# A change to a kernel

A Trainium2 kernel in raw Bass. Each change is traced through the code before it is run; then its result is given, and at the end why.

## The inputs

From the reference program:

~~~python
D_MODEL = 1024
BATCH = 1
SEQ = 512
DEPTH = 2
DEC_BATCH = 1
DEC_SEQ = 64
PAST_LEN = 128
CHUNK = 64
LEFT_CHUNKS = 8
BAND_PAST = LEFT_CHUNKS * CHUNK
BAND = BAND_PAST + CHUNK
N_HEADS = 16
HEAD_DIM = D_MODEL // N_HEADS
REL_CLIP = 128
N_REL = 2 * REL_CLIP + 1
CONV_WIDTH = 31
CONV_STATE = CONV_WIDTH - 1
N_GROUPS = 4
EXPERTS_PER_GROUP = 8
N_EXPERTS = N_GROUPS * EXPERTS_PER_GROUP
TOP_K_IN_GROUP = 2
D_EXPERT = D_MODEL // 4
N_MIXERS = 2
N_ATTN_LAYERS = (DEPTH + 1) // 2
N_CONV_LAYERS = DEPTH // 2
RMS_EPS = 1e-6
LN_EPS = 1e-5
KV_KEEP = min(BAND_PAST, PAST_LEN)
kernel_name = 'streaming_chunkattn_conformerconv_hmoe'
_drawn_inputs = setup_inputs
def setup_inputs(seed: int = 0) -> dict:
    key = jax.random.key(seed)
    ks = jax.random.split(key, 26)
    f32 = jnp.float32
    D = D_MODEL
    A, C, L = N_ATTN_LAYERS, N_CONV_LAYERS, DEPTH
    def nrm(k, shape, scale):
        return jax.random.normal(k, shape, f32) * scale
    return {
        'x_prompt': nrm(ks[0], (BATCH, SEQ, D), 1.0),
        'x_sample': nrm(ks[1], (DEC_BATCH, DEC_SEQ, D), 1.0),
        'cache_attn_k': nrm(ks[2], (A, DEC_BATCH, KV_KEEP, N_HEADS, HEAD_DIM), 1.0),
        'cache_attn_v': nrm(ks[3], (A, DEC_BATCH, KV_KEEP, N_HEADS, HEAD_DIM), 1.0),
        'cache_conv': nrm(ks[4], (C, DEC_BATCH, CONV_STATE, D), 0.5),
        'norm_mix': 1.0 + nrm(ks[5], (L, D), 0.05),
        'norm_ffn': 1.0 + nrm(ks[6], (L, D), 0.05),
        'norm_final': 1.0 + nrm(ks[7], (D,), 0.05),
        'w_qkv': nrm(ks[8], (A, D, 3 * D), D ** -0.5),
        'w_o': nrm(ks[9], (A, D, D), D ** -0.5),
        'rel_table': nrm(ks[10], (A, N_HEADS, N_REL), 0.5),
        'w_pw1': nrm(ks[11], (C, D, 2 * D), D ** -0.5),
        'b_pw1': nrm(ks[12], (C, 2 * D), 0.02),
        'w_dw': nrm(ks[13], (C, CONV_WIDTH, D), CONV_WIDTH ** -0.5),
        'b_dw': nrm(ks[14], (C, D), 0.02),
        'ln_g': 1.0 + nrm(ks[15], (C, D), 0.05),
        'ln_b': nrm(ks[16], (C, D), 0.02),
        'w_pw2': nrm(ks[17], (C, D, D), D ** -0.5),
        'b_pw2': nrm(ks[18], (C, D), 0.02),
        'w_group': nrm(ks[19], (L, D, N_GROUPS), D ** -0.5),
        'b_group': nrm(ks[20], (L, N_GROUPS), 0.01),
        'w_router': nrm(ks[21], (L, D, N_EXPERTS), D ** -0.5),
        'b_router': nrm(ks[22], (L, N_EXPERTS), 0.01),
        'w_gate': nrm(ks[23], (L, N_EXPERTS, D, D_EXPERT), D ** -0.5),
        'w_up': nrm(ks[24], (L, N_EXPERTS, D, D_EXPERT), D ** -0.5),
        'w_down': nrm(ks[25], (L, N_EXPERTS, D_EXPERT, D), D_EXPERT ** -0.5),
    }
def setup_inputs(seed=0):
    import zlib
    import numpy as np
    out = dict(_drawn_inputs(seed))
    spreads = {}
    factors = {'ln_b': 2.939}
    for name, (base, spread) in spreads.items():
        noise = np.random.default_rng([zlib.crc32(name.encode()), seed]).standard_normal(out[name].shape)
        drawn = base * np.exp(spread * noise) if base else spread * noise
        out[name] = __import__('jax').numpy.asarray(drawn.astype(out[name].dtype))
    for name, factor in factors.items():
        out[name] = (out[name] * factor).astype(out[name].dtype)
    return out
~~~

## The kernel

This version passes the check below. Parts that the changes do not touch are left out, as marked.

~~~python
from contextlib import ExitStack
import concourse.bass as bass
from concourse import mybir
F32 = mybir.dt.float32
I32 = mybir.dt.int32
ALU = mybir.AluOpType
ACT = mybir.ActivationFunctionType
AX = mybir.AxisListType
P = 128
TAPS_HALF = 64
BIG = 3.0e38
class Steps:
    def __init__(self, engine, sem):
        self.engine, self.sem, self.base, self.count = engine, sem, 0, 0
    def done(self, instruction):
        instruction.then_inc(self.sem, 1)
        self.count += 1
        self.engine.wait_ge(self.sem, self.base + self.count)
    def enter(self, turn, per_turn):
        self.base, self.start = turn * per_turn + self.count, self.count
        self.count = 0
    def leave(self, turns, per_turn):
        assert self.count == per_turn, self.count
        self.base, self.count = 0, self.start + turns * per_turn
def encoder(nc, x_prompt, x_sample, cache_attn_k, cache_attn_v, cache_conv,
# ... lines 26 to 29 left out
    SEQ, D = x_prompt.shape[1:]
    DEC = x_sample.shape[1]
    TOKENS = SEQ + DEC
    TILES = SEQ // P + 1
    rows = [P] * (TILES - 1) + [DEC]
    C = D // P
    KEEP, HEADS, HD = cache_attn_k.shape[2:]
    PAIRS = HEADS // 2
    NREL = rel_rev.shape[2]
    CHUNK = TAPS_HALF
    TAPS = w_dw.shape[1]
    STATE = TAPS - 1
    GROUPS = w_group.shape[2]
    EXPERTS = w_router.shape[2]
    PER_GROUP = EXPERTS // GROUPS
    FE = w_gate.shape[3]
    FC = FE // P
    LAYERS = w_gate.shape[0]
    HALF = D // 2
    CAP = P // 2
    EPAIRS = EXPERTS // 2
    MAXQ = (TOKENS - 1) // CAP
    OVER = 2 * ((2 * TOKENS // CAP + 1) // 2)
    OPAIRS = OVER // 2
    RC = GROUPS + EXPERTS
    assert HD == CHUNK == DEC and HEADS * HD == D and KEEP == P and C == 8 and FC == 2
    SCALE = float(HD) ** -0.5
    KCOLS = SEQ + KEEP + DEC
    WIN = 2 * P
    EXT = P - 1 + WIN
    SPAN = STATE + SEQ + STATE + DEC
    OUTS = SPAN - STATE
    UNITS = 2 * TILES
    with ExitStack() as ctx:
        def sb(name, shape, dt=F32):
            return ctx.enter_context(nc.sbuf_tensor(name, shape, dt))
        def sem(name):
            return ctx.enter_context(nc.semaphore(name))
        bank = [ctx.enter_context(nc.psum_tensor(f"bank{i}", [P, 512], F32)) for i in range(8)]
        bias_rows = nc.dram_tensor("bias_rows", [P, HEADS, EXT], F32).ap()
        SLOTS = (EXPERTS + OVER) * CAP
        x_sorted = nc.dram_tensor("x_sorted", [SLOTS, D], F32).ap()
        y_sorted = nc.dram_tensor("y_sorted", [SLOTS, D], F32).ap()
        x = sb("x", [P, TILES, D])
        xn_flat = sb("xn_flat", [P, TILES * D])
# ... lines 75 to 77 left out
        gain = sb("gain", [P, 2, D])
        ident = sb("ident", [P, P])
# ... lines 80 to 90 left out
        tok = sb("tok", [P, 24, TILES])
        down_iota = sb("down_iota", [P, EXPERTS])
        up_iota = sb("up_iota", [P, EXPERTS])
        qrow = sb("qrow", [P, MAXQ])
        qcmp = sb("qcmp", [P, TILES, EXPERTS])
        ecnt = sb("ecnt", [P, 6, EXPERTS])
# ... lines 97 to 102 stand in the diff
        up_i = sb("up_i", [P, OVER + EXPERTS], I32)
        slot = sb("slot", [P, 2, TILES], I32)
        gate_w = sb("gate_w", [P, 2, TILES])
        soft = sb("soft", [P, 3, 5])
        xn = xn_flat[:].rearrange("p (j d) -> p j d", j=TILES)
        xn_cp = xn_flat[:].rearrange("p (j c q) -> p j q c", j=TILES, c=C)
        xt = xt_flat[:, 0:C * TOKENS].rearrange("p (c t) -> p c t", c=C)
        yg = xt_flat[:].rearrange("p (j d) -> p j d", j=TILES)
        def cut(flat, sizes):
            out, at = [], 0
            for n in sizes:
                out.append(flat[:, at:at + n])
                at += n
            assert at <= flat.shape[1], (at, flat.shape)
            return out
        W3 = 3 * C * P
        part = cut(ring[:, 0, :], [W3, W3] + [2 * TOKENS, KCOLS, (TILES + 1) * P] * 2)
# ... lines 120 to 123 left out
        part = cut(ring[:, 1, :], [HEADS * WIN, C * D])
        bias_flat = part[0]
        bias = part[0].rearrange("p (h m) -> p h m", h=HEADS)
        wo_sb = part[1].rearrange("p (c n) -> p c n", c=C)
        part = cut(work[:], [5 * SEQ, 2 * SEQ, 2 * 2 * P, 2 * P, EXT + 1])
# ... lines 129 to 136 left out
        part = cut(work[:], [D, D, D, D, FE, FE, FE, D])
        xe = part[0:2]
        xte = [a.rearrange("p (c r) -> p c r", c=C) for a in part[2:4]]
        sg, hid, hts = part[4], part[5], part[6].rearrange("p (c r) -> p c r", c=FC)
        hid_cp = hid.rearrange("p (c q) -> p q c", c=FC)
        ysb = [part[7], gain[:, 1, :]]
        part = cut(work[:], [2 * C * P, 2 * C * P, SPAN, SPAN, TOKENS])
        wp = [part[s].rearrange("p (w c n) -> p w c n", w=2, c=C) for s in range(2)]
        u = part[2:4]
        sig = part[4]
        dw_flat = xn_flat[:, 0:C * TOKENS]
        dw = dw_flat.rearrange("p (c t) -> p c t", c=C)
# ... lines 149 to 161 stand in the diff
        ident0 = sem("ident0")
        rel_in = sem("rel_in"); rel_ext = sem("rel_ext"); rel_out = sem("rel_out"); bias_in = sem("bias_in")
        bias_masked = sem("bias_masked"); zeros_in = sem("zeros_in"); wo_in = sem("wo_in")
        squares = sem("squares"); meansq = sem("meansq"); rooted = sem("rooted"); normed = sem("normed")
        turned = sem("turned"); turn_ev_a = sem("turn_ev_a"); turn_ev_d = sem("turn_ev_d")
        dve_steps = sem("dve_steps"); act_steps = sem("act_steps"); pool_steps = sem("pool_steps")
        wa_in = [sem(f"wa_in{s}") for s in range(2)]; vc_in = [sem(f"vc_in{s}") for s in range(2)]
        q_mm = sem("q_mm"); k_mm = sem("k_mm"); small_mm = sem("small_mm"); v_mm = sem("v_mm"); v4_mm = sem("v4_mm")
        q_ev = sem("q_ev"); k_ev = sem("k_ev"); small_ev = sem("small_ev"); v_ev = sem("v_ev"); v4_ev = sem("v4_ev")
        score_mm = sem("score_mm"); score_free = sem("score_free"); maxed = sem("maxed"); exped = sem("exped")
        probs = sem("probs"); pt_mm = sem("pt_mm"); pt_ev = sem("pt_ev"); os_mm = sem("os_mm"); os_ev = sem("os_ev")
        op_mm = sem("op_mm"); op_ev = sem("op_ev"); krow_mm = sem("krow_mm"); krow_ev = sem("krow_ev")
        kv_out = [sem(f"kv_out{s}") for s in range(2)]
        proj_mm = sem("proj_mm"); proj_ev = sem("proj_ev")
        route_mm = sem("route_mm"); gates_max = sem("gates_max"); gates_exp = sem("gates_exp")
        second = sem("second"); second_exp = sem("second_exp"); picks = sem("picks"); ranks = sem("ranks")
        routed = sem("routed"); scattered = sem("scattered"); gathered = [sem(f"gathered{j}") for j in range(TILES)]
        combined = sem("combined")
        class ExpertSems:
            def __init__(self, tag, slots=2):
                two = lambda n: [sem(f"{tag}_{n}{s}") for s in range(slots)]
                self.y_free = sem(f"{tag}_y_free") if slots == 1 else None
                self.x_in, self.gu_in, self.dn_in, self.y_out = two("x_in"), two("gu_in"), two("dn_in"), two("y_out")
                (self.xt_mm, self.xt_ev_a, self.xt_ev_d, self.gu_mm, self.silu, self.hid, self.ht_mm, self.ht_ev,
                 self.dn_mm, self.y_ev_a, self.y_ev_d) = (
                    sem(f"{tag}_{n}") for n in ("xt_mm", "xt_ev_a", "xt_ev_d", "gu_mm", "silu", "hid", "ht_mm", "ht_ev",
                                                "dn_mm", "y_ev_a", "y_ev_d"))
        base = ExpertSems("ex")
        extras = [ExpertSems(f"ov{l}", 1) for l in range(LAYERS)]
        extra_end = sem("extra_end")
# ... lines 192 to 198 stand in the diff
        y_ready = sem("y_ready"); out_done = sem("out_done")
        dyn = bass.ds
        FREE = 1
        def norm_act(act, steps, n):
            for j in range(TILES):
                r = rows[j]
# ... lines 205 to 210 left out
        def norm_dve(dve, steps, n):
            dve.wait_ge(squares, TILES * (n + 1))
            nc.vector.tensor_scalar(ss[:, 1, :], ss[:, 0, :], 1.0 / D, 1e-6, ALU.mult, ALU.add).then_inc(meansq, 1)
# ... lines 214 to 217 left out
            for j in range(TILES):
# ... lines 219 to 223 left out
                nc.vector.scalar_tensor_tensor(out, src, ss[0:r, 2, j:j + 1], g, ALU.mult, ALU.mult).then_inc(normed, 1)
        def turn_pe(pe, n):
            for j in range(TILES):
                r = rows[j]
                pe.wait_ge(normed, TILES * n + j + 1)
                at = TILES * n + j
                if at >= 2:
                    pe.wait_ge(turn_ev_a, at - 1)
                    pe.wait_ge(turn_ev_d, at - 1)
# ... lines 233 to 237 left out
        def turn_copy(eng, copy, n, j, half, done):
            r, at = rows[j], TILES * n + j
# ... lines 240 to 261 left out
        def project_pe(pe, n, act_t, w):
            for j in range(TILES):
                for h in range(2):
                    at = 2 * TILES * n + 2 * j + h
# ... lines 266 to 272 left out
        def project_dve(dve, steps, n, bias_row):
            for j in range(TILES):
                for h in range(2):
                    at = 2 * TILES * n + 2 * j + h
# ... lines 277 to 408 left out
        def attn_act(act, steps):
            def query_copy(n, s):
                act.wait_ge(q_mm, n + 1)
                for h in range(2):
                    hd = slice(h * HD, (h + 1) * HD)
                    ins = nc.scalar.activation(qz[s][hd, h, 0:SEQ], bank[0][hd, :], ACT.Copy, scale=SCALE)
# ... lines 415 to 469 left out
        def attn_dve(dve, steps):
# ... lines 471 to 481 left out
            def add_bias(n, uu):
# ... lines 483 to 495 left out
                nc.vector.tensor_tensor(prob[0:q, b, far:nk], src[0:q, far:nk],
                                        bias_flat[0:q, dyn(hh * WIN + b0, near)], ALU.add).then_inc(score_free, 1)
# ... lines 498 to 500 left out
            def normalise(n, uu):
# ... lines 502 to 505 left out
                nc.vector.tensor_scalar(prob[0:q, b, 0:nk], prob[0:q, b, 0:nk], soft[0:q, 2, b:b + 1], None,
                                        ALU.mult).then_inc(probs, 1)
            def sample_copy(n):
                dve.wait_ge(os_mm, n + 1)
                nc.vector.tensor_copy(xn_flat[:, dyn(n * TOKENS + SEQ, DEC)], bank[2][:, 0:DEC]).then_inc(os_ev, 1)
            def prompt_copy(n):
                dve.wait_ge(op_mm, n + 1)
                nc.vector.tensor_copy(xn_flat[:, dyn(n * TOKENS, SEQ)], bank[7][:]).then_inc(op_ev, 1)
            def pair(n, s, k, more):
# ... lines 515 to 517 left out
                for uu in range(UNITS):
                    normalise(n, uu)
                    if uu + 2 < UNITS:
                        add_bias(n, uu + 2)
                    if uu == 3:
                        sample_copy(n)
                        if more:
                            key_copy(n + 1, s2)
                    if uu == 9 and more:
                        value_copy(n + 1, s2, k2)
# ... lines 528 to 534 stand in the diff
            dve.wait_ge(bias_masked, 1)
            key_copy(0, 0)
            value_copy(0, 0, 0)
            value4_copy(0, 0, 0)
            PER = 2 * UNITS
            with dve.Fori(0, PAIRS // 2 - 1) as it:
                steps.enter(it, PER)
# ... lines 542 to 548 left out
        def heads2d(a):
            return a.rearrange("t h d -> t (h d)")
        def attn_sync(sp):
            wq = w_qkv[0].rearrange("(p c) n -> p c n", c=C)
            def load(n, s):
                for w in range(3):
                    sp.dma_start(wa[s][:, w, :, :], wq[:, :, dyn(w * D + n * P, P)]).then_inc(wa_in[s], 16)
# ... lines 556 to 575 stand in the diff
                    sp.wait_ge(v4_mm, n + 1)
# ... lines 577 to 582 stand in the diff
                pool.wait_ge(v_ev, n + 1)
                pool.wait_ge(v4_ev, n + 1)
                for src, dst in ((k_rows[:, s, 0, :], kp_out[0, 0]), (vv[s][:, TILES - 2, :], vp_out[0, 0])):
# ... lines 586 to 594 stand in the diff
            pe.wait_ge(small_in, 64 * (l + 1))
            for j in range(TILES):
                for c in range(C):
                    mm = nc.tensor.matmul(bank[4][0:rows[j], j * RC:(j + 1) * RC], xt_tile(c, j), router_w[:, c, :],
                                          start=c == 0, stop=c == C - 1)
            mm.then_inc(route_mm, 1)
# ... lines 601 to 615 left out
        def router_dve(dve, steps, l):
# ... lines 617 to 648 left out
            V.tensor_tensor(picked[:], hot[:, 0, :, :], hot[:, 1, :, :], ALU.add).then_inc(picks, 1)
# ... lines 650 to 659 left out
            for q in range(MAXQ):
                do(V.tensor_scalar(ecnt[:, 2, :], ecnt[:, 0, :], float(CAP * (q + 1)), None, ALU.is_gt))
                do(V.tensor_tensor(ecnt[:, 1, :], ecnt[:, 1, :], ecnt[:, 2, :], ALU.add))
            do(V.memset(ecnt[:, 3, :], 0.0))
            do(V.tensor_tensor_scan(ecnt[:, 4, :], ecnt[:, 1, :], ecnt[:, 3, :], 0.0, ALU.add, ALU.add))
            do(V.tensor_tensor(ecnt[:, 5, :], ecnt[:, 4, :], ecnt[:, 1, :], ALU.subtract))
            do(V.tensor_tensor(ocmp[:], orow[:].unsqueeze(2).to_broadcast([P, OVER, EXPERTS]),
# ... lines 667 to 673 stand in the diff
                                 (8, over_tiles(up_iota[:])), (9, over_tiles(ecnt[:, 5, :]))):
                    do(V.tensor_tensor(qcmp[:], h, col, ALU.mult))
                    do(V.tensor_reduce(tok[:, out, :], qcmp[:], AX.X, ALU.add))
                do(V.memset(tok[:, 10, :], 0.0))
                for q in range(MAXQ):
                    do(V.tensor_scalar(tok[:, 11, :], tok[:, 7, :], float(CAP * (q + 1)), None, ALU.is_ge))
# ... lines 680 to 684 left out
                do(V.tensor_tensor(tok[:, 12, :], tok[:, 12, :], tok[:, 13, :], ALU.mult))
                do(V.tensor_tensor(tok[:, 12, :], tok[:, 12, :], tok[:, 8, :], ALU.add))
                do(V.tensor_tensor(tok[:, 12, :], tok[:, 12, :], tok[:, 10, :], ALU.subtract))
                do(V.scalar_tensor_tensor(tok[:, 14, :], tok[:, 12, :], float(CAP), tok[:, 7, :], ALU.mult, ALU.add))
                V.tensor_copy(slot[:, k, :], tok[:, 14, :]).then_inc(routed, 1)
        def scatter_pool(pool, l):
# ... lines 691 to 697 stand in the diff
                                            xn[0:rows[j], j, :], None, bounds_check=SLOTS - 1,
                                            oob_is_err=True).then_inc(scattered, 16)
        def gather_pool(pool, l):
            for s in range(2):
                pool.wait_ge(base.y_out[s], 16 * (EPAIRS // 2) * (l + 1) + 16)
            pool.wait_ge(extra_end, l + 1)
            pool.wait_ge(scattered, 16 * 2 * TILES * (l + 1))
            for j in range(TILES):
                for k in range(2):
                    dst = (xn, yg)[k]
                    pool.indirect_dma_start(dst[0:rows[j], j, :], None, y_sorted,
                                            bass.IndirectOffsetOnAxis(slot[0:rows[j], k, j:j + 1], 0),
                                            bounds_check=SLOTS - 1, oob_is_err=True).then_inc(gathered[j], 16)
        def combine_dve(dve, steps, l):
            for j in range(TILES):
# ... lines 713 to 716 left out
                nc.vector.scalar_tensor_tensor(x[0:r, j, :], yg[0:r, j, :], gate_w[0:r, 1, j:j + 1],
                                               x[0:r, j, :], ALU.mult, ALU.add).then_inc(combined, 1)
        def ex_turn_pe(pe, m, i, s, k):
            pe.wait_ge(m.x_in[s], 16 * (k + 1))
            pe.wait_ge(m.xt_ev_a, i + FREE)
            pe.wait_ge(m.xt_ev_d, i + FREE)
# ... lines 723 to 725 left out
        def ex_up_pe(pe, m, i, s, k, loads):
            pe.wait_ge(m.xt_ev_a, i + 1 + FREE)
            pe.wait_ge(m.xt_ev_d, i + 1 + FREE)
# ... lines 729 to 735 left out
        def ex_down_pe(pe, m, i, s, k, loads):
# ... lines 737 to 743 left out
            pe.wait_ge(m.y_ev_d, i + FREE)
# ... lines 745 to 751 left out
        def ex_turn_copy(eng, copy, m, i, s, half, done):
            eng.wait_ge(m.xt_mm, i + 1)
            copy(xte[s][:, 4 * half:4 * half + 4, :], bank[half][:].rearrange("p (c r) -> p c r", c=4)).then_inc(done, 1)
        def ex_silu_act(act, m, i, s):
            act.wait_ge(m.gu_mm, i + 1)
            act.wait_ge(m.hid, i + FREE)
            nc.scalar.activation(sg, bank[2 + s][:, 0:FE], ACT.Silu).then_inc(m.silu, 1)
        def ex_hid_dve(dve, m, i, s):
            dve.wait_ge(m.silu, i + 1)
            nc.vector.tensor_tensor(hid_cp, sg.rearrange("p (q c) -> p q c", c=FC),
                                    bank[2 + s][:, FE:2 * FE].rearrange("p (q c) -> p q c", c=FC), ALU.mult).then_inc(m.hid, 1)
# ... lines 763 to 765 left out
        def ex_y_copy(eng, copy, m, i, s, k, half, done):
            eng.wait_ge(m.dn_mm, i + 1)
            if m is base:
                eng.wait_ge(m.y_out[s], 16 * k + 16)
            else:
                eng.wait_ge(m.y_free, i + FREE)
            copy(ysb[s][:, half * HALF:(half + 1) * HALF], bank[5 + half][:]).then_inc(done, 1)
        def rows_of(a, i):
            return a[dyn(i * P, P), :]
        def turns(eng, body, l, steps=None):
            first = EPAIRS * l
            with eng.Fori(0, EPAIRS // 2 - 1) as it:
                for s in range(2):
                    body(first + 2 * it + s, s, first // 2 + it, 2 * it + s, True)
# ... lines 780 to 788 stand in the diff
            def body(i, s, k, local, more):
                ex_up_pe(pe, base, i, s, k, 2)
                if more:
                    ex_turn_pe(pe, base, i + 1, (s + 1) % 2, k + (s + 1) // 2)
                ex_down_pe(pe, base, i, s, k, 1)
            turns(pe, body, l)
            extra = extras[l]
            def further(i):
                ex_turn_pe(pe, extra, i, 0, i)
                ex_up_pe(pe, extra, i, 0, i, 4)
                ex_down_pe(pe, extra, i, 0, i, 2)
            extra_turns(pe, l, further)
        def experts_act(act, l):
            ex_turn_copy(act, nc.scalar.copy, base, EPAIRS * l, 0, 0, base.xt_ev_a)
            def body(i, s, k, local, more):
                ex_silu_act(act, base, i, s)
                if more:
                    ex_turn_copy(act, nc.scalar.copy, base, i + 1, (s + 1) % 2, 0, base.xt_ev_a)
                ex_y_copy(act, nc.scalar.copy, base, i, s, k, 0, base.y_ev_a)
            turns(act, body, l)
            extra = extras[l]
            def further(i):
                ex_turn_copy(act, nc.scalar.copy, extra, i, 0, 0, extra.xt_ev_a)
                ex_silu_act(act, extra, i, 0)
                ex_y_copy(act, nc.scalar.copy, extra, i, 0, i, 0, extra.y_ev_a)
            extra_turns(act, l, further)
        def experts_dve(dve, l):
            ex_turn_copy(dve, nc.vector.tensor_copy, base, EPAIRS * l, 0, 1, base.xt_ev_d)
            def body(i, s, k, local, more):
                ex_hid_dve(dve, base, i, s)
                if more:
                    ex_turn_copy(dve, nc.vector.tensor_copy, base, i + 1, (s + 1) % 2, 1, base.xt_ev_d)
                ex_ht_dve(dve, base, i)
                ex_y_copy(dve, nc.vector.tensor_copy, base, i, s, k, 1, base.y_ev_d)
            turns(dve, body, l)
            extra = extras[l]
            def further(i):
                ex_turn_copy(dve, nc.vector.tensor_copy, extra, i, 0, 1, extra.xt_ev_d)
                ex_hid_dve(dve, extra, i, 0)
                ex_ht_dve(dve, extra, i)
                ex_y_copy(dve, nc.vector.tensor_copy, extra, i, 0, i, 1, extra.y_ev_d)
            extra_turns(dve, l, further)
        def gu_load(sp, l, p, s):
            for w, src in enumerate((w_gate, w_up)):
                sp.dma_start(wgu[s][:, w, :, :, :].rearrange("p e c f -> p e (c f)"),
                             src[l, dyn(2 * p, 2)].rearrange("e (p c) f -> p e (c f)", c=C)).then_inc(base.gu_in[s], 16)
        def dn_load(sp, l, p, s):
            sp.dma_start(wdn[s].rearrange("p e c n -> p e (c n)"),
                         w_down[l, dyn(2 * p, 2)].rearrange("e (p c) n -> p e (c n)", c=FC)).then_inc(base.dn_in[s], 16)
        def first_loads(sp, l, s):
            if s == 0 and l == 0:
                sp.wait_ge(op_ev, PAIRS + FREE)
                for b in range(2):
                    sp.wait_ge(kv_out[b], 64 * PAIRS // 2 + 16)
# ... lines 843 to 846 left out
        def experts_sync(sp, l):
            sp.wait_ge(scattered, 16 * 2 * TILES * (l + 1))
            for s in range(2):
                sp.dma_start(xe[s], rows_of(x_sorted, s)).then_inc(base.x_in[s], 16)
            def body(i, s, k, local, more):
                if local is not None and not isinstance(local, int):
                    sp.wait_ge(base.xt_mm, i + 1)
                    sp.dma_start(xe[s], rows_of(x_sorted, local + 2)).then_inc(base.x_in[s], 16)
                    sp.wait_ge(base.gu_mm, i + 1)
                    gu_load(sp, l, local + 2, s)
                    sp.wait_ge(base.dn_mm, i + 1)
                    dn_load(sp, l, local + 2, s)
# ... lines 859 to 869 stand in the diff
                    for w, src in enumerate((w_gate, w_up)):
                        sp.dma_start(wgu[0][:, w, e, :, :].rearrange("p c f -> p (c f)"),
# ... lines 872 to 884 stand in the diff
            def load(cc, s):
                for w in range(2):
                    sp.dma_start(wp[s][:, w, :, :], wp1[:, :, dyn(w * D + cc * P, P)]).then_inc(wp_in[s], 16)
            for s in range(2):
                load(s, s)
            sp.dma_start(w2, w_pw2[0].rearrange("(c p) n -> p c n", p=P)).then_inc(w2_in, 16)
            sp.dma_start(raw[0:TAPS, :], w_dw[0]).then_inc(raw_in, 16)
            for n, row in enumerate((b_dw[0], ln_g[0], ln_b[0], b_pw1[0, 0:D], b_pw1[0, D:2 * D])):
                sp.dma_start(raw[TAPS + n:TAPS + n + 1, :], row.rearrange("(a n) -> a n", a=1)).then_inc(raw_in, 16)
            first_loads(sp, 1, 0)
            with sp.Fori(0, C // 2 - 1) as it:
                for s in range(2):
                    sp.wait_ge(glu_mm, 2 * it + s + 1)
                    load(2 * it + s + 2, s)
        def conv_small_pe(pe):
# ... lines 900 to 903 left out
            pe.wait_ge(x_in, 48)
            for c in range(C):
                mm = nc.tensor.transpose(bank[6][:, c * STATE:(c + 1) * STATE], conv_cache[0:STATE, c * P:(c + 1) * P],
                                         ident[0:STATE, 0:STATE])
            mm.then_inc(raw_mm, 1)
        def conv_pe(pe):
# ... lines 910 to 929 stand in the diff
            mm.then_inc(last_mm, 1)
            pe.wait_ge(conv_done, C + CONV_LEAD)
            for c in range(C):
                nc.tensor.matmul(bank[5][:], mean_w[:], dw[:, c, 0:SEQ], start=c == 0, stop=c == C - 1)
            for c in range(C):
                mm = nc.tensor.matmul(bank[6][:, 0:DEC], mean_w[:], dw[:, c, SEQ:TOKENS], start=c == 0, stop=c == C - 1)
# ... lines 936 to 946 left out
        def conv_act(act, steps):
            act.wait_ge(raw_mm, 1)
            nc.scalar.copy(chan, bank[5][:, 0:C * NV].rearrange("p (c v) -> p c v", c=C)).then_inc(raw_ev, 1)
            act.wait_ge(raw_mm, 2)
            nc.scalar.copy(state, bank[6][:, 0:C * STATE].rearrange("p (c k) -> p c k", c=C)).then_inc(raw_ev, 1)
            act.wait_ge(raw_ev, 2)
            def fill(n, s):
                act.wait_ge(conv_done, n - 1 + CONV_LEAD)
                nc.scalar.copy(cvec[s], chan_flat[:, dyn(n * NV, NV)])
                nc.scalar.copy(u[s][:, STATE + SEQ:2 * STATE + SEQ],
                               state_flat[:, dyn(n * STATE, STATE)]).then_inc(u_filled, 1)
# ... lines 958 to 969 stand in the diff
                for s in range(2):
                    chunk(2 * it + s, s)
            act.wait_ge(last_mm, 1)
            for h in range(2):
                ins = nc.scalar.copy(last_rows[0:2 * STATE, h * HALF:(h + 1) * HALF], bank[h][0:2 * STATE, :])
            ins.then_inc(last_ev, 1)
# ... lines 976 to 978 left out
            nc.scalar.activation(sig[:], sig[:], ACT.Sqrt).then_inc(std_done, 1)
            act.wait_ge(scaled, 1)
            for c in range(C):
                nc.scalar.activation(dw[:, c, :], dw[:, c, :], ACT.Silu, bias=chan[:, c, TAPS + 2:TAPS + 3],
                                     scale=chan[:, c, TAPS + 1:TAPS + 2]).then_inc(swished, 1)
        CONV_LEAD = 2
        conv_cache = sb("conv_cache", [STATE, D])
        last_rows = raw
# ... lines 987 to 1019 stand in the diff
                            bank[6][:, 0:DEC].unsqueeze(1).to_broadcast([P, C, DEC]), ALU.subtract).then_inc(centred, 1)
            dve.wait_ge(var_mm, 1)
            V.tensor_scalar(sig[:, 0:SEQ], bank[5][:], 1e-5, None, ALU.add)
            V.tensor_scalar(sig[:, SEQ:TOKENS], bank[6][:, 0:DEC], 1e-5, None, ALU.add).then_inc(var_ev, 1)
            dve.wait_ge(std_done, 1)
            steps.done(V.reciprocal(sig[:], sig[:]))
            V.tensor_tensor(dw, dw, sig[:].unsqueeze(1).to_broadcast([P, C, TOKENS]), ALU.mult).then_inc(scaled, 1)
            dve.wait_ge(gain_in, 16 * B_PW2_LOAD)
            project_dve(dve, steps, 1, gain[:, 0, :])
        CONSTS = 5
        block = ctx.enter_context(nc.Block())
        @block.sync
        def _(sp):
            xp = x_prompt[0].rearrange("(j p) d -> p j d", p=P)
            sp.dma_start(x[:, 0:TILES - 1, :], xp).then_inc(x_in, 16)
            sp.dma_start(x[0:DEC, TILES - 1, :], x_sample[0]).then_inc(x_in, 16)
            sp.dma_start(gain[:, 0, :], broadcast(norm_mix[0])).then_inc(gain_in, 16)
            attn_sync(sp)
            sp.dma_start(conv_cache[:], cache_conv[0, 0]).then_inc(x_in, 16)
            for l in range(LAYERS):
                sp.wait_ge(normed, TILES * (2 * l + 1))
                if l == 1:
                    sp.dma_start(gain[:, 0, :], broadcast(b_pw2[0])).then_inc(gain_in, 16)
                    conv_sync(sp)
                    sp.wait_ge(last_ev, 1)
                    sp.dma_start(cp_out[0, 0], last_rows[0:STATE, :]).then_inc(out_done, 16)
                    sp.dma_start(cs_out[0, 0], last_rows[STATE:2 * STATE, :]).then_inc(out_done, 16)
                    sp.wait_ge(proj_ev, 2 * TILES * 2)
                    sp.wait_ge(out_done, 32)
                sp.dma_start(gain[:, 0, :], broadcast(norm_ffn[l])).then_inc(gain_in, 16)
# ... lines 1050 to 1057 left out
                sp.dma_start(gain[:, 0, :], broadcast(norm_mix[l + 1] if l + 1 < LAYERS else norm_final)).then_inc(gain_in, 16)
# ... lines 1059 to 1064 left out
        def _(pool):
            steps = Steps(pool, pool_steps)
            for t, fill, cmp, pat, mult, b in ((ident, 1.0, ALU.not_equal, [[-1, P]], 1, 0),):
                steps.done(pool.memset(t[:], 0.0))
                pool.affine_select(out=t[:], in_=t[:], compare_op=cmp, fill=fill, base=b, pattern=pat,
                                   channel_multiplier=mult).then_inc(ident0, 1)
# ... lines 1071 to 1079 left out
            steps.done(pool.memset(ss[:], 1.0))
            steps.done(pool.iota(down_i[:], [[-1, EXPERTS]], base=EXPERTS, channel_multiplier=0))
            steps.done(pool.iota(up_i[:], [[1, OVER + EXPERTS]], base=0, channel_multiplier=0))
            steps.done(pool.tensor_copy(down_iota[:], down_i[:]))
            steps.done(pool.tensor_copy(up_iota[:], up_i[:, 0:EXPERTS]))
            steps.done(pool.tensor_copy(orow[:], up_i[:, 0:OVER]))
# ... lines 1086 to 1093 stand in the diff
                gather_pool(pool, l)
        @block.scalar
        def _(act):
            steps = Steps(act, act_steps)
            act.wait_ge(consts, CONSTS)
            norm_act(act, steps, 0)
# ... lines 1100 to 1112 left out
        def _(dve):
# ... lines 1114 to 1116 left out
            V.tensor_copy(rel_sb[0:HEADS, 0:P - 1], rel_sb[0:HEADS, P - 1:P].to_broadcast([HEADS, P - 1])).then_inc(rel_ext, 1)
            dve.wait_ge(consts, CONSTS)
# ... lines 1119 to 1175 left out
~~~

## The check

Each version is built for the chip and then run in the instruction-level simulator with its race detector on. The run must end, and the outputs must be finite and agree with the reference within bounds. A version can fail by a data race, a semaphore race, a deadlock, NaN or inf, wrong values, a read of memory that it has not written, or a refusal by the build. The simulator fills memory that was never written with NaN and refuses most reads of bytes that still belong to an earlier tile.

## Change 1, to the kernel above

~~~diff
--- before.py
+++ after.py
@@ -97,6 +97,8 @@
         orow = sb("orow", [P, OVER])
         ocmp = sb("ocmp", [P, OVER, EXPERTS])
         oexp = sb("oexp", [P, OVER])
+        ofew = sb("ofew", [P, OPAIRS])
+        opairs = sb("opairs", [P, 1])
         over_expert = sb("over_expert", [P, OVER], I32)
         over_count = sb("over_count", [P, 1], I32)
         down_i = sb("down_i", [P, EXPERTS], I32)
@@ -149,13 +151,15 @@
         w2 = ring[:, 1, 0:C * D].rearrange("p (c n) -> p c n", c=C)
         NV = TAPS + 5
         rest = ring[:, 1, C * D:]
-        part = cut(rest, [C * NV, C * STATE, NV, NV, C * 2 * STATE, OUTS, OUTS])
+        PE_TAPS = 6
+        part = cut(rest, [C * NV, C * STATE, NV, NV, C * 2 * STATE, OUTS, OUTS, PE_TAPS * P, PE_TAPS * P])
         chan_flat, state_flat, last_flat = part[0], part[1], part[4]
         chan = part[0].rearrange("p (c v) -> p c v", c=C)
         state = part[1].rearrange("p (c k) -> p c k", c=C)
         cvec = part[2:4]
         last_u = part[4].rearrange("p (c k) -> p c k", c=C)
         acc = part[5:7]
+        diag = [a.rearrange("p (t q) -> p t q", t=PE_TAPS) for a in part[7:9]]
         raw = gain[:, 1, :]
         sq = xt_flat[:, 0:C * TOKENS]
         x_in = sem("x_in"); small_in = sem("small_in"); gain_in = sem("gain_in"); consts = sem("consts")
@@ -192,7 +196,7 @@
         raw_in = sem("raw_in"); raw_mm = sem("raw_mm"); raw_ev = sem("raw_ev")
         wp_in = [sem(f"wp_in{s}") for s in range(2)]; w2_in = sem("w2_in")
         glu_mm = sem("glu_mm"); sig_done = sem("sig_done"); glu_done = sem("glu_done"); cvec_done = sem("cvec_done")
-        u_filled = sem("u_filled"); last_done = sem("last_done"); conv_done = sem("conv_done")
+        u_filled = sem("u_filled"); last_done = sem("last_done"); conv_done = sem("conv_done"); diag_done = sem("diag_done"); conv_mm = sem("conv_mm")
         last_mm = sem("last_mm"); last_ev = sem("last_ev")
         mean_mm = sem("mean_mm"); centred = sem("centred"); sq_done = sem("sq_done"); var_mm = sem("var_mm")
         var_ev = sem("var_ev"); std_done = sem("std_done"); scaled = sem("scaled"); swished = sem("swished")
@@ -528,7 +532,7 @@
                         value4_copy(n + 1, s2, k2)
                 prompt_copy(n)
             dve.sem_inc(score_free, SC_LEAD)
-            for begins_free in (op_ev, glu_done, *(x for m in (base, *extras) for x in (m.xt_ev_d, m.y_ev_d, m.hid))):
+            for begins_free in (op_ev, *(x for m in (base, *extras) for x in (m.xt_ev_d, m.y_ev_d, m.hid))):
                 dve.sem_inc(begins_free, FREE)
             dve.wait_ge(bias_in, 16)
             nc.vector.memset(bias[0:CHUNK, :, WIN - CHUNK:WIN], -BIG).then_inc(bias_masked, 1)
@@ -556,20 +560,17 @@
                 sp.dma_start(kcache[:, s, :], heads2d(cache_attn_k[0, 0])[:, cols(n)]).then_inc(wa_in[s], 16)
             def load_v(n, s):
                 sp.dma_start(vv[s][:, TILES, :], heads2d(cache_attn_v[0, 0])[:, cols(n)]).then_inc(vc_in[s], 16)
-            for s in range(2):
-                load(s, s)
-                load_v(s, s)
             sp.dma_start(rel_sb[0:HEADS, P - 1:P - 1 + WIN], rel_rev[0, :, 0:WIN]).then_inc(rel_in, 16)
+            load(0, 0)
+            load_v(0, 0)
             sp.wait_ge(rel_ext, 1)
             sp.dma_start(bias_rows.rearrange("r h m -> h r m"),
                          rel_sb[0:HEADS, 0:EXT].unsqueeze(1).to_broadcast([HEADS, P, EXT])).then_inc(rel_out, 16)
+            load(1, 1)
+            load_v(1, 1)
             sp.wait_ge(rel_out, 16)
             sp.dma_start(bias, bass.AP(bias_rows.tensor, P - 1, [[HEADS * EXT - 1, P], [EXT, HEADS], [1, WIN]])).then_inc(bias_in, 16)
             sp.dma_start(wo_sb, w_o[0].rearrange("(c p) n -> p c n", p=P)).then_inc(wo_in, 16)
-            sp.wait_ge(consts, CONSTS)
-            for s, (a, b) in enumerate(((0, OPAIRS // 2), (OPAIRS // 2, OPAIRS))):
-                sp.dma_start(y_sorted[EXPERTS * CAP + a * P:EXPERTS * CAP + b * P, :].rearrange("(a p) d -> p a d", p=P),
-                             gain[:, 1, :].unsqueeze(1).to_broadcast([P, b - a, D])).then_inc(base.y_out[s], 16)
             with sp.Fori(0, PAIRS // 2 - 1) as it:
                 for s in range(2):
                     n = 2 * it + s
@@ -577,6 +578,10 @@
                     load(n + 2, s)
                     sp.wait_ge(os_mm, n + 1)
                     load_v(n + 2, s)
+            sp.wait_ge(consts, CONSTS)
+            for s, (a, b) in enumerate(((0, OPAIRS // 2), (OPAIRS // 2, OPAIRS))):
+                sp.dma_start(y_sorted[EXPERTS * CAP + a * P:EXPERTS * CAP + b * P, :].rearrange("(a p) d -> p a d", p=P),
+                             gain[:, 1, :].unsqueeze(1).to_broadcast([P, b - a, D])).then_inc(base.y_out[s], 16)
         def attn_pool(pool):
             def store(n, s):
                 pool.wait_ge(krow_ev, n + 1)
@@ -586,9 +591,15 @@
                     pool.dma_start(heads2d(dst)[:, cols(n)], src).then_inc(kv_out[s], 16)
                 for src, dst in ((k_rows[0:DEC, s, 1, :], ks_out[0, 0]), (vv[s][0:DEC, TILES - 1, :], vs_out[0, 0])):
                     pool.dma_start(heads2d(dst)[KEEP - DEC:KEEP, cols(n)], src).then_inc(kv_out[s], 16)
+            zeros = lambda a: gain[:, 1, :].unsqueeze(1).to_broadcast([P, a, D])
+            x_rows = x_sorted.rearrange("(a p) d -> p a d", p=P)
+            few = SLOTS // P // PAIRS
             with pool.Fori(0, PAIRS // 2) as it:
                 for s in range(2):
                     store(2 * it + s, s)
+                    pool.dma_start(x_rows[:, dyn((2 * it + s) * few, few), :], zeros(few)).then_inc(zeros_in, 16)
+            rest = SLOTS // P - PAIRS * few
+            pool.dma_start(x_rows[:, PAIRS * few:SLOTS // P, :], zeros(rest)).then_inc(zeros_in, 16)
         def router_pe(pe, l):
             pe.wait_ge(turn_ev_a, TILES * (2 * l + 2))
             pe.wait_ge(turn_ev_d, TILES * (2 * l + 2))
@@ -667,7 +678,9 @@
                                ecnt[:, 4, :].unsqueeze(1).to_broadcast([P, OVER, EXPERTS]), ALU.is_ge))
             do(V.tensor_reduce(oexp[:], ocmp[:], AX.X, ALU.add))
             do(V.tensor_scalar(over_expert[:], oexp[:], float(EXPERTS - 1), None, ALU.min))
-            do(V.tensor_copy(over_count[:], ecnt[:, 4, EXPERTS - 1:EXPERTS]))
+            do(V.tensor_scalar(ofew[:], orow[:, 0:OVER:2], ecnt[:, 4, EXPERTS - 1:EXPERTS], None, ALU.is_lt))
+            do(V.tensor_reduce(opairs[:], ofew[:], AX.X, ALU.add))
+            do(V.tensor_copy(over_count[:], opairs[:]))
             for k in range(2):
                 h = hot[:, k, :, :]
                 for out, col in ((7, bank[5][:, 0:TILES * EXPERTS].rearrange("p (j e) -> p j e", e=EXPERTS)),
@@ -691,7 +704,7 @@
             pool.wait_ge(routed, 2 * (l + 1))
             pool.wait_ge(normed, TILES * (2 * l + 2))
             if l == 0:
-                pool.wait_ge(zeros_in, 16)
+                pool.wait_ge(zeros_in, 16 * (PAIRS + 1))
             for j in range(TILES):
                 for k in range(2):
                     pool.indirect_dma_start(x_sorted, bass.IndirectOffsetOnAxis(slot[0:rows[j], k, j:j + 1], 0),
@@ -780,9 +793,9 @@
             for s in range(2):
                 body(first + EPAIRS - 2 + s, s, (first + EPAIRS) // 2 - 1, EPAIRS - 2 + s, s == 0)
         def extra_turns(eng, l, body):
-            count = eng.value_load(over_count[0:1, 0:1], min_val=0, max_val=OVER)
+            count = eng.value_load(over_count[0:1, 0:1], min_val=0, max_val=OPAIRS)
             with eng.If(count > 0):
-                with eng.Fori(0, OPAIRS) as it:
+                with eng.Fori(0, count) as it:
                     body(it)
         def experts_pe(pe, l):
             ex_turn_pe(pe, base, EPAIRS * l, 0, EPAIRS // 2 * l)
@@ -859,11 +872,8 @@
                 sp.wait_ge(base.y_ev_a, i + 1 + FREE)
                 sp.wait_ge(base.y_ev_d, i + 1 + FREE)
                 sp.dma_start(rows_of(y_sorted, local), ysb[s]).then_inc(base.y_out[s], 16)
-            turns(sp, body, l)
-            for s in range(2):
-                sp.wait_ge(base.y_out[s], 16 * (EPAIRS // 2) * (l + 1) + 16)
             extra = extras[l]
-            def further(o):
+            def extra_loads(o):
                 sp.dma_start(xe[0], rows_of(x_sorted, EPAIRS + o)).then_inc(extra.x_in[0], 16)
                 for e in range(2):
                     expert = sp.value_load(over_expert[0:1, dyn(2 * o + e, 1)], min_val=0, max_val=EXPERTS - 1)
@@ -872,13 +882,29 @@
                                      src[l, dyn(expert, 1)].rearrange("e (p c) f -> p (e c f)", c=C)).then_inc(extra.gu_in[0], 16)
                     sp.dma_start(wdn[0][:, e, :, :].rearrange("p c n -> p (c n)"),
                                  w_down[l, dyn(expert, 1)].rearrange("e (p c) n -> p (e c n)", c=FC)).then_inc(extra.dn_in[0], 16)
+            def extra_store(o):
                 sp.wait_ge(extra.y_ev_a, o + 1 + FREE)
                 sp.wait_ge(extra.y_ev_d, o + 1 + FREE)
                 sp.dma_start(rows_of(y_sorted, EPAIRS + o), ysb[0]).then_inc(extra.y_out[0], 16)
                 sp.wait_ge(extra.y_out[0], 16 * (o + 1))
                 sp.sem_inc(extra.y_free, 1)
             sp.sem_inc(extra.y_free, FREE)
-            extra_turns(sp, l, further)
+            count = sp.value_load(over_count[0:1, 0:1], min_val=0, max_val=OPAIRS)
+            with sp.Fori(0, EPAIRS // 2 - 1) as it:
+                for s in range(2):
+                    body(EPAIRS * l + 2 * it + s, s, 0, 2 * it + s, True)
+            body(EPAIRS * (l + 1) - 2, 0, 0, EPAIRS - 2, True)
+            with sp.If(count > 0):
+                extra_loads(0)
+            body(EPAIRS * (l + 1) - 1, 1, 0, EPAIRS - 1, False)
+            for s in range(2):
+                sp.wait_ge(base.y_out[s], 16 * (EPAIRS // 2) * (l + 1) + 16)
+            with sp.If(count > 1):
+                with sp.Fori(1, count) as o:
+                    extra_store(o - 1)
+                    extra_loads(o)
+            with sp.If(count > 0):
+                extra_store(count - 1)
             sp.sem_inc(extra_end, 1)
         def conv_sync(sp):
             wp1 = w_pw1[0].rearrange("(p c) n -> p c n", c=C)
@@ -910,20 +936,35 @@
             conv_small_pe(pe)
             pe.wait_ge(turn_ev_a, TILES * 3)
             pe.wait_ge(turn_ev_d, TILES * 3)
-            def chunk(n, s, k):
+            def glu(n, s, k):
                 pe.wait_ge(wp_in[s], 32 * (k + 1))
-                pe.wait_ge(glu_done, n + FREE)
+                pe.wait_ge(glu_done, n - 1 + CONV_LEAD)
                 for w in range(2):
                     for c in range(C):
-                        nc.tensor.matmul(bank[w][:], wp[s][:, w, c, :], xt[:, c, 0:SEQ], start=c == 0, stop=c == C - 1)
+                        nc.tensor.matmul(bank[3 * s + w][:], wp[s][:, w, c, :], xt[:, c, 0:SEQ], start=c == 0, stop=c == C - 1)
                 for w in range(2):
                     for c in range(C):
-                        mm = nc.tensor.matmul(bank[2][:, w * DEC:(w + 1) * DEC], wp[s][:, w, c, :], xt[:, c, SEQ:TOKENS],
-                                              start=c == 0, stop=c == C - 1)
+                        mm = nc.tensor.matmul(bank[3 * s + 2][:, w * DEC:(w + 1) * DEC], wp[s][:, w, c, :],
+                                              xt[:, c, SEQ:TOKENS], start=c == 0, stop=c == C - 1)
                 mm.then_inc(glu_mm, 1)
-            with pe.Fori(0, C // 2) as it:
+            def taps(n, s):
+                pe.wait_ge(glu_done, n + 1 + CONV_LEAD)
+                pe.wait_ge(diag_done, n + 1)
+                pe.wait_ge(conv_done, n + CONV_LEAD)
+                for b, at, m in ((6, 0, SEQ), (7, STATE + SEQ, DEC)):
+                    for t in range(PE_TAPS):
+                        mm = nc.tensor.matmul(bank[b][:, 0:m], diag[s][:, t, :], u[s][:, at + t:at + t + m],
+                                              start=t == 0, stop=t == PE_TAPS - 1)
+                mm.then_inc(conv_mm, 1)
+            pe.wait_ge(raw_ev, 2)
+            glu(0, 0, 0)
+            with pe.Fori(0, C // 2 - 1) as it:
                 for s in range(2):
-                    chunk(2 * it + s, s, it)
+                    glu(2 * it + s + 1, 1 - s, it + s)
+                    taps(2 * it + s, s)
+            glu(C - 1, 1, C // 2 - 1)
+            for s in range(2):
+                taps(C - 2 + s, s)
             pe.wait_ge(last_done, C + FREE)
             for c in range(C):
                 mm = nc.tensor.transpose(bank[c // 4][0:2 * STATE, (c % 4) * P:(c % 4 + 1) * P], last_u[:, c, :], ident[:])
@@ -958,12 +999,15 @@
             def chunk(n, s):
                 fill(n, s)
                 act.wait_ge(u_filled, n + 1)
+                for t in range(PE_TAPS):
+                    ins = nc.scalar.activation(diag[s][:, t, :], ident[:], ACT.Copy, scale=cvec[s][:, t:t + 1])
+                ins.then_inc(diag_done, 1)
                 act.wait_ge(glu_mm, n + 1)
-                act.wait_ge(glu_done, n + FREE)
+                act.wait_ge(glu_done, n + CONV_LEAD)
                 g = cvec[s][:, TAPS + 4:TAPS + 5]
-                nc.scalar.activation(sig[:, 0:SEQ], bank[1][:], ACT.Sigmoid, bias=g)
-                nc.scalar.activation(sig[:, SEQ:TOKENS], bank[2][:, DEC:2 * DEC], ACT.Sigmoid, bias=g).then_inc(sig_done, 1)
-                act.wait_ge(glu_done, n + 1 + FREE)
+                nc.scalar.activation(sig[:, 0:SEQ], bank[3 * s + 1][:], ACT.Sigmoid, bias=g)
+                nc.scalar.activation(sig[:, SEQ:TOKENS], bank[3 * s + 2][:, DEC:2 * DEC], ACT.Sigmoid, bias=g).then_inc(sig_done, 1)
+                act.wait_ge(glu_done, n + 1 + CONV_LEAD)
                 nc.scalar.copy(last_flat[:, dyn(2 * n * STATE, STATE)], u[s][:, SEQ:SEQ + STATE])
                 nc.scalar.copy(last_flat[:, dyn((2 * n + 1) * STATE, STATE)], u[s][:, SPAN - STATE:SPAN]).then_inc(last_done, 1)
             with act.Fori(0, C // 2) as it:
@@ -987,33 +1031,44 @@
         def conv_dve(dve, steps):
             V = nc.vector
             dve.sem_inc(conv_done, CONV_LEAD)
+            dve.sem_inc(glu_done, CONV_LEAD)
             for s in range(2):
                 steps.done(V.memset(u[s][:, 0:STATE], 0.0))
-            def chunk(n, s):
+            def gated(n, s):
                 a = cvec[s][:, TAPS + 3:TAPS + 4]
                 dve.wait_ge(u_filled, n + 1)
                 dve.wait_ge(sig_done, n + 1)
+                V.scalar_tensor_tensor(u[s][:, STATE:STATE + SEQ], bank[3 * s][:], a, sig[:, 0:SEQ], ALU.add, ALU.mult)
+                V.scalar_tensor_tensor(u[s][:, SPAN - DEC:SPAN], bank[3 * s + 2][:, 0:DEC], a, sig[:, SEQ:TOKENS],
+                                       ALU.add, ALU.mult).then_inc(glu_done, 1)
+                dve.wait_ge(glu_done, n + 1 + CONV_LEAD)
+            def taps(n, s):
+                w = lambda t: cvec[s][:, t:t + 1]
+                t = PE_TAPS
+                steps.done(V.tensor_scalar(acc[s], u[s][:, t:t + OUTS], w(t), cvec[s][:, TAPS:TAPS + 1], ALU.mult, ALU.add))
+                for t in range(PE_TAPS + 1, TAPS):
+                    steps.done(V.scalar_tensor_tensor(acc[s], u[s][:, t:t + OUTS], w(t), acc[s], ALU.mult, ALU.add))
+            def add(n, s):
+                dve.wait_ge(conv_mm, n + 1)
                 dve.wait_ge(last_done, n + FREE)
-                V.scalar_tensor_tensor(u[s][:, STATE:STATE + SEQ], bank[0][:], a, sig[:, 0:SEQ], ALU.add, ALU.mult)
-                V.scalar_tensor_tensor(u[s][:, SPAN - DEC:SPAN], bank[2][:, 0:DEC], a, sig[:, SEQ:TOKENS],
-                                       ALU.add, ALU.mult).then_inc(glu_done, 1)
-                dve.wait_ge(glu_done, n + 1 + FREE)
-                w = lambda t: cvec[s][:, t:t + 1]
-                steps.done(V.tensor_scalar(acc[s], u[s][:, 0:OUTS], w(0), cvec[s][:, TAPS:TAPS + 1], ALU.mult, ALU.add))
-                for t in range(1, TAPS - 1):
-                    steps.done(V.scalar_tensor_tensor(acc[s], u[s][:, t:t + OUTS], w(t), acc[s], ALU.mult, ALU.add))
-                t = TAPS - 1
-                V.scalar_tensor_tensor(xn_flat[:, dyn(n * TOKENS, SEQ)], u[s][:, t:t + SEQ], w(t),
-                                       acc[s][:, 0:SEQ], ALU.mult, ALU.add)
-                V.scalar_tensor_tensor(xn_flat[:, dyn(n * TOKENS + SEQ, DEC)], u[s][:, SPAN - DEC:SPAN], w(t),
-                                       acc[s][:, OUTS - DEC:OUTS], ALU.mult, ALU.add).then_inc(conv_done, 1)
+                V.tensor_tensor(xn_flat[:, dyn(n * TOKENS, SEQ)], bank[6][:], acc[s][:, 0:SEQ], ALU.add)
+                V.tensor_tensor(xn_flat[:, dyn(n * TOKENS + SEQ, DEC)], bank[7][:, 0:DEC], acc[s][:, OUTS - DEC:OUTS],
+                                ALU.add).then_inc(conv_done, 1)
             dve.wait_ge(raw_ev, 2)
-            PER = 2 * (TAPS - 1)
-            with dve.Fori(0, C // 2) as it:
+            gated(0, 0)
+            PER = 2 * (TAPS - PE_TAPS)
+            with dve.Fori(0, C // 2 - 1) as it:
                 steps.enter(it, PER)
                 for s in range(2):
-                    chunk(2 * it + s, s)
-            steps.leave(C // 2, PER)
+                    taps(2 * it + s, s)
+                    gated(2 * it + s + 1, 1 - s)
+                    add(2 * it + s, s)
+            steps.leave(C // 2 - 1, PER)
+            taps(C - 2, 0)
+            gated(C - 1, 1)
+            add(C - 2, 0)
+            taps(C - 1, 1)
+            add(C - 1, 1)
             dve.wait_ge(mean_mm, 1)
             V.tensor_tensor(dw[:, :, 0:SEQ], dw[:, :, 0:SEQ], bank[5][:].unsqueeze(1).to_broadcast([P, C, SEQ]), ALU.subtract)
             V.tensor_tensor(dw[:, :, SEQ:TOKENS], dw[:, :, SEQ:TOKENS],
@@ -1086,8 +1141,6 @@
             pool.sem_inc(consts, CONSTS)
             pool.dma_start(heads2d(ks_out[0, 0])[0:KEEP - DEC, :], heads2d(cache_attn_k[0, 0])[DEC:KEEP, :]).then_inc(kv_out[0], 16)
             pool.dma_start(heads2d(vs_out[0, 0])[0:KEEP - DEC, :], heads2d(cache_attn_v[0, 0])[DEC:KEEP, :]).then_inc(kv_out[1], 16)
-            pool.dma_start(x_sorted.rearrange("(a p) d -> p a d", p=P),
-                           gain[:, 1, :].unsqueeze(1).to_broadcast([P, SLOTS // P, D])).then_inc(zeros_in, 16)
             attn_pool(pool)
             for l in range(LAYERS):
                 scatter_pool(pool, l)
~~~

### Trace

1. Hunks in order.
 - Allocations: `ofew` [P,9], `opairs` [P,1].
 - Conv views: `PE_TAPS = 6`, `diag` cut from `rest` of `ring[:, 1]`.
 - Semaphores `diag_done`, `conv_mm`.
 - `glu_done` leaves `begins_free`.
 - `attn_sync`: loads reordered, the two `y_sorted` zero DMAs move behind the loop.
 - `attn_pool`: zeroing of `x_sorted` is split in nine DMAs on `zeros_in`.
 - Router: `over_count` becomes a count of pairs; the scatter waits for 16*9.
 - `extra_turns`: `Fori(0, count)`.
 - `experts_sync`: first extra load moves before pair 15, the extra loop is rebuilt.
 - Conv on PE, ACT and DVE: glu banks 0-2/3-5, six taps on PE into banks 6/7, DVE reordered into `gated`, `taps`, `add`.
 - The single zero DMA is removed.

2. Space. The `rest` pieces are 288+240+36+36+480+606+606+768+768 = 3828 floats. `cut(ring[:, 1, :], [HEADS * WIN, C * D])` needs 4096+8192 = 12288, so behind `C * D` at least 4096 floats remain. It fits. `ofew` and `opairs` add 40 bytes; the whole SBUF total cannot be formed from the printed lines.

3. Zeroing. SLOTS = 50*64 = 3200, so there are 25 row blocks. `few` = 3; the loop covers 0..23 (last start 21), and the remainder covers 24. That is nine DMAs, and `16 * (PAIRS + 1)` = 144 is their full sum. The source `gain[:, 1, :]` is next written as `ysb[1]`, which needs `x_sorted` scattered first, hence `zeros_in` complete. The local `rest` does not rebind the outer one. For `y_sorted`, blocks 0-3 use `y_out[0]` and 4-8 use `y_out[1]`. Could pair 1 write `ysb[1]` while the first DMA still reads gain? Each copying engine handled pair 0 first and waited for `y_out[0]` >= 16, so no.

4. Attention loads. `rel_ext` comes from DVE ahead of its `consts` wait; the lines just before it are left out. `wa_in` and `vc_in` receive the same increments per slot. No wait in the printed lines needs load 1 before `rel_ext`.

5. Router. `orow[:, 0:OVER:2]` is 0,2,..,16, nine columns. Those below the total T number ceil(T/2), the pairs required. The scalar is a [P,1] fp32 operand, legal for VectorE. The result is copied to int32 before `routed`. SP reads `over_count` after its `scattered` wait, which implies `routed`.

6. Conv PE order: glu 0, then glu n+1 and taps n for n = 0..5, then glu 7, taps 6, taps 7. Slots: at it=0 s=1, `glu(2, 0, 1)` waits for `wp_in[0]` >= 64, the second load of slot 0. At it=2 s=1, `glu(6, 0, 3)` waits for 128. All agree. `glu_done` starts at 2 and reads n+3 after `gated(n)`; glu n waits for n+1, which is `gated(n-2)`, and that came after the sigmoid reading the same banks. `conv_small_pe` banks 5 and 6 are covered by `pe.wait_ge(raw_ev, 2)`.

7. Taps. PE waits for `glu_done` n+3, `diag_done` n+1 and `conv_done` n+2 (`add(n-1)`, last reader of banks 6/7). `diag` is diagonal, so lhsT.T changes nothing. The sample start 542+t matches `acc` at OUTS-64 = 542. `add` has one PSUM input and waits for `conv_mm`. Steps: 1+24 = 25 per chunk, PER = 50, three turns, so `steps.leave(3, 50)` matches.

8. Reuse in conv. Does `gated(n)`, having lost its `last_done` wait, overwrite `u[s]` columns 512..541 that ACT still copies for chunk n-2? It waits for `sig_done` n+1, whose ACTIVATE follows that copy on ACT; the Trainium skill's PSUM page calls the ScalarE queue strict FIFO and says engine-attached updates fire on completion. `cvec`, `diag` and the state columns are refilled after `conv_done` n+1, meaning `add(n-2)`, itself behind `conv_mm`. Closed.

9. Progress. At n=3: ACT fill 3 needs `add(1)`, DVE order is taps 2, gated 3, add 2, and `add(1)` precedes them. PE issues glu 3 before taps 2, and glu 3 needs `gated(1)`. No cycle. The last trip, `add(7)`, needs taps 7, which needs `add(6)`, issued earlier.

10. Extra loads. `extra_loads(0)` is issued after body 14, which waited for `y_ev_a` and `y_ev_d` of pair 14. So PE has finished with `xe[0]`, `wgu[0]` and `wdn[0]`. Those targets are free.

11. Output buffer of the extras. Body 14 ends with `sp.dma_start(rows_of(y_sorted, local), ysb[s]).then_inc(base.y_out[s], 16)`, reading `ysb[0]`. The first extra copy also writes `ysb[0]`, guarded by `eng.wait_ge(m.y_free, i + FREE)`, which for i=0 is >= 1. Which event supplies that 1? `sp.sem_inc(extra.y_free, FREE)`. In the old order it stood behind the waits on both `base.y_out[s]`, so it meant that the base stores had landed. Now it precedes the base loop, and those `y_out` waits come after body 15. The guard is open from the start.

12. Is another order present? In layer 0 the store of pair 14 brings `y_out[0]` to 16*8+16 = 144. ACT and DVE last waited on `y_out[0]` in pair 14 itself, k=7, for 128, which is pair 12's store. Pair 15 waits on `y_out[1]` only. PE's extra turn waits for `extra.x_in`, `gu_in`, `dn_in` and extra event counts. SP issues the extra DMAs behind the store without waiting for it, and the Trainium skill's DMA page says DMAs on one queue or engine are not ordered in completion; the ordering available is the completion semaphore. SP's later `wait_ge(base.y_out[s], ...)` gates only SP, and the extra y copy does not depend on it. So the store's read of `ysb[0]` and the extra copy's write are unordered whenever a layer has `count > 0`.

13. Does that happen with these inputs? 1152 assignments over 32 experts average 36, and an extra tile needs one expert above 64. That is far out for even routing; layer 1 has a shared component in its tokens (the mean of the Silu before `w_pw2`), which skews the counts. The exact counts cannot be formed by hand. The change prefetches the first extra pair, which makes sense mainly where extras do run.

14. Rest of the extra path. For o >= 1, `extra_store(o - 1)` waits for `y_out` 16*o before raising `y_free`, and `extra_loads(o)` follows `y_ev`. With count 3: load 0, (store 0, load 1), (store 1, load 2), store 2. This matches three trips on the other engines. Whether `Fori` accepts a loaded count cannot be seen here.

15. Weighing. Conv, zeroing and router close. The one fault is the early `y_free` increment, a write of `ysb[0]` against pair 14's store in flight. It is certain as an unordered pair if any layer overflows, and absent otherwise. The forecast is a data race, with a pass left if no expert exceeds 64 rows.

Verdict before the run: it fails with a data race (chance of passing: 42 in 100).

### Result

The version passed the check.

## Why change 1 passed

A near version failed with a data race:

~~~text
PsumBankConflict: PSUM bank conflict (core 0): PE WRITE(bank5) and the earlier Activation READ(bank5) both use PSUM bank 5, partitions 0-31, and nothing orders them: the earlier instruction is Activation instruction #324 and engine PE is only synchronized with Activation instructions through #323.
Prior Instruction I-1380 : ACT TensorCopy wait:S[raw_mm]>=1 out=[dt.float32@ring_set+20480:[[24576, 128], [1, 288]]] in=[dt.float32@bank5_set:[[512, 128], [1, 288]]]  update:S[raw_ev]++1
[cut]
~~~

From that version to this one:

~~~diff
--- before.py
+++ after.py
@@ -957,4 +957,5 @@
                                               start=t == 0, stop=t == PE_TAPS - 1)
                 mm.then_inc(conv_mm, 1)
+            pe.wait_ge(raw_ev, 2)
             glu(0, 0, 0)
             with pe.Fori(0, C // 2 - 1) as it:
~~~

The change moves the odd chunks' GLU matmuls to banks 3, 4 and 5: `bank[3 * s + 2]` with s=1 is bank 5. That bank still holds the small transposes, which ACT copies to `chan` as C*NV = 8*36 = 288 columns. The message's `TensorCopy` reads exactly `[1, 288]` of bank 5 and updates `raw_ev`.

In the near version `glu(0)` touches banks 0 to 2. `glu(1)` then waits for `glu_done` >= 1-1+2 = 2, which `dve.sem_inc(glu_done, CONV_LEAD)` alone supplies. Its other wait, on `wp_in[1]`, concerns weights. Nothing on PE follows the ACT read, so the checker reports PE's write. The message does not name the writer's source line; `glu(1)` is the likely one.

The added `pe.wait_ge(raw_ev, 2)` needs both ACT copies complete, from banks 5 and 6, before any GLU matmul. Bank 6 had a second guard: `taps(0)` waits for `gated(0)`, issued after DVE's own `raw_ev` wait.

Before the change GLU used banks 0 to 2, and bank 5 was next written after `conv_done`, behind that DVE wait. The deciding rule, that two engines on one bank and quadrant must be ordered, comes from the message and the Trainium skill's PSUM page.

The trace in hindsight. The forecast was wrong. Step 12 went wrong in taking the store of `ysb[0]` and the extra copy as unordered. It used the DMA page's rule on completion, but the hazard is the store's read against a later write. The same page says that within one queue of one SDMA engine a later descriptor's completion guarantees that the earlier one has finished reading. The store and `sp.dma_start(xe[0], rows_of(x_sorted, EPAIRS + o))` are both 128-row DMAs from SP, so both run on k = 16 engines. PE's extra turn waits for the full `x_in`, and the extra copy follows through `dn_mm`.

So by that page the passing version is safe there on a chip, although `y_free` is raised early. Whether the checker models this, or whether `count` was 0 in this run, is not shown. Step 15's "certain" therefore falls too, and step 13's guess about routing decided nothing.

Step 6 named the right line for banks 5 and 6, but never said that `glu(1)` writes bank 5 with its `glu_done` wait already met.

To carry over. When a change spreads matmuls over more PSUM banks, find each new bank's last reader and a wait on PE that covers it, discounting waits met by an initial increment. For a buffer read by a DMA, check whether a later full completion on the same queue and engines already proves the read finished.
